# A change to a kernel

A Trainium2 kernel in raw Bass. Each change is traced through the code before it is run; then its result is given, and at the end why.

## The inputs

From the reference program:

~~~python
D_MODEL = 1024
BATCH = 1
SEQ = 1024
DEPTH = 2
GRID_W = 64
Q_BLOCK = 128
HEAD_DIM = 64
EPS = 1e-6
ROPE_THETA = 10000.0
A_HEADS = 8
A_KV_HEADS = 2
A_GROUPS = A_HEADS // A_KV_HEADS
A_Q = A_HEADS * HEAD_DIM
A_KV = A_KV_HEADS * HEAD_DIM
A_OUT = A_Q
B_HEADS = 8
B_NOPE = 64
B_ROPE = 32
B_V = 64
B_Q_LORA = 256
B_KV_LORA = 128
B_OUT = B_HEADS * B_V
C_HEADS = 16
C_KV_HEADS = 4
C_GROUPS = C_HEADS // C_KV_HEADS
C_Q = C_HEADS * HEAD_DIM
C_KV = C_KV_HEADS * HEAD_DIM
WINDOW = 128
EVEN_IN = A_Q + 2 * A_KV + A_OUT + B_Q_LORA + B_KV_LORA + B_ROPE + B_OUT
EVEN_MIX = A_OUT + B_OUT
ODD_IN = C_Q + 2 * C_KV + C_Q
ODD_MIX = C_Q
N_EVEN = (DEPTH + 1) // 2
N_ODD = DEPTH // 2
DEPTH_2 = 1
CHUNK = 64
D_MIX = D_MODEL
D_LRU = D_MIX // 2
LRU_BLOCKS = 8
LRU_BLOCK = D_LRU // LRU_BLOCKS
CONV_WIDTH = 4
LRU_C = 8.0
GLA_HEADS = 4
GLA_DV = (D_MIX - D_LRU) // GLA_HEADS
GLA_DK = GLA_DV // 2
GLA_K = GLA_HEADS * GLA_DK
GLA_V = GLA_HEADS * GLA_DV
GATE_RANK = 16
GATE_TAU = 16.0
def setup_inputs(seed=0):
    out = dict(first_inputs(seed))
    for name, value in second_inputs(seed + 1).items():
        if name != "x":
            out[name + "_2"] = value
    return out
def setup_inputs(seed=0):
    import zlib
    import numpy as np
    out = dict(_drawn_inputs(seed))
    spreads = {}
    factors = {'norm_w': 8.0,
     'a_q_norm': 8.0,
     'a_k_norm': 8.0,
     'b_q_lora_norm': 8.0,
     'b_kv_lora_norm': 8.0,
     'c_sink': 8.0,
     'norm1_2': 2.899,
     'lru_ba_2': 36.326,
     'lru_bi_2': 32.542,
     'gla_b_alpha_2': 8.0,
     'gla_norm_2': 6.818,
     'norm2_2': 4.29,
     'final_norm_2': 7.767,
     'conv_b_2': 3.217}
    for name, (base, spread) in spreads.items():
        noise = np.random.default_rng([zlib.crc32(name.encode()), seed]).standard_normal(out[name].shape)
        drawn = base * np.exp(spread * noise) if base else spread * noise
        out[name] = __import__('jax').numpy.asarray(drawn.astype(out[name].dtype))
    for name, factor in factors.items():
        out[name] = (out[name] * factor).astype(out[name].dtype)
    return out
~~~

## The kernel

This version passes the check below. Parts that the changes do not touch are left out, as marked.

~~~python
from contextlib import ExitStack
import numpy as np
import concourse.bass as bass
from concourse import mybir
F32 = mybir.dt.float32
F32R = mybir.dt.float32r
ALU = mybir.AluOpType
ACT = mybir.ActivationFunctionType
AX_X = mybir.AxisListType.X
P = 128
SEQ = 1024
DM = 1024
# ... lines 13 to 15 left out
HD = 64
# ... lines 17 to 19 left out
A_HEADS, A_KV = 8, 2
B_HEADS, B_NOPE, B_ROPE = 8, 64, 32
# ... lines 22 to 30 left out
E_Q, E_K, E_V, E_GA, E_CQ, E_CKV, E_KR, E_GB = 0, 512, 640, 768, 1280, 1536, 1664, 1696
O_Q, O_K, O_V, O_G = 0, 1024, 1280, 1536
S_LX, S_LG, S_Q, S_K, S_V, S_G, S_Z = 0, 512, 1024, 1280, 1536, 2048, 2560
def shape_constants():
    f = np.float32
# ... lines 36 to 51 stand in the diff
    row, col = tok // GRID_W, tok % GRID_W
    ar, ac = angles(row, HD // 2), angles(col, HD // 2)
    a64 = np.concatenate([ar, ar, ac, ac])
    ang_a = np.concatenate([a64, a64])
    at = angles(tok, B_ROPE)
    ang_b = np.tile(np.concatenate([at, at]), (4, 1))
    rel = np.arange(WIN)[None, :] - P - np.arange(P)[:, None]
    away = np.where(np.abs(rel) <= P, -np.abs(rel), -1e30).astype(f)
# ... lines 60 to 68 stand in the diff
        at += v.shape[1]
    return np.ascontiguousarray(np.concatenate([v.astype(f) for v in parts.values()], 1)), where
class Signal:
    def __init__(self, sem, known):
        self.sem, self.known, self.n, self.values = sem, known, 0, {}
    def up(self, *key, by=1):
        self.n += by
        self.values[key] = self.n
        return self.sem, by
    def landed(self, *key):
        return self.up(*key, by=16)
    def at(self, *key):
        return self.sem, (1 if self.known is None else self.known[key])
# ... lines 82 to 88 left out
    def up(self, *key):
        return self.chain.up(self.name, *key)
    def at(self, *key):
        return self.chain.at(self.name, *key)
def rows(i, n=P):
    return slice(i * n, (i + 1) * n)
def halves(h):
    return slice(h * HALF, (h + 1) * HALF)
def build(nc, d, where, known):
    pe, act, dve, pool, sp = nc.tensor, nc.scalar, nc.vector, nc.gpsimd, nc.sync
    ctx = ExitStack()
    signals = {}
    def signal(name):
        signals[name] = Signal(ctx.enter_context(nc.semaphore(name)), known[name] if known else None)
        return signals[name]
    BASE = 16512
    def place(name, kb, shape, dt=F32):
        return nc.alloc_sbuf_tensor_at(name, shape, dt, offset=BASE + int(kb * 1024))
    def const(name):
        a, n = where[name]
        return d["consts"][:, a:a + n]
    ps = ctx.enter_context(nc.psum_tensor("ps", [P, 8, HALF], F32))
    def pair(b, r=slice(0, P)):
        return ps[r, b:b + 2, :].rearrange("p b n -> p (b n)")
# ... lines 113 to 153 left out
    def cols(w, c0, m=P):
        v = w.rearrange("(k p) n -> p k n", p=P)
        return lambda dst: [(dst, v[:, :, c0:c0 + m])]
# ... lines 157 to 163 left out
    ev_act, ev_dve = signal("ev_act"), signal("ev_dve")
    def evicted(t):
        return (ev_act if tiles[t].gone == "act" else ev_dve).at(t)
    def sp_weights(t):
# ... lines 168 to 170 left out
        for dst, src in tiles[t].pieces(raw):
            sp.dma_start(dst, src).then_inc(*w_loaded[t % 2].landed(t))
# ... lines 173 to 185 left out
    def pe_feature(t, k, high, low):
# ... lines 187 to 192 left out
        for n, (wt, x) in enumerate(((wh, high), (wh, low), (wl, high))):
            for h in range(2):
                last = pe.matmul(ps[0:w.m, 2 * s + h, :], wt[:, k, :], x[:, k, halves(h)],
# ... lines 196 to 214 left out
    def act_evict(t, dst, func=ACT.Copy, scale=1.0):
        act.wait_ge(*w_used.at(t))
        act.activation(dst, pair(2 * (t % 2), slice(0, tiles[t].m)), func, scale=scale).then_inc(*ev_act.up(t))
# ... lines 218 to 220 left out
    EVEN_KR = tile(cols(even_in, E_KR, B_ROPE), m=B_ROPE)
    QK_ORDER = (4, 0, 1, 2, 3)
    EVEN_QK = [tile(cols(even_in, E_Q + i * P)) for i in QK_ORDER]
    EVEN_GATES = [tile(cols(even_in, c0 + i * P)) for i in range(4) for c0 in (E_GA, E_GB)]
    EVEN_PROJ = EVEN_LAT + [EVEN_V, EVEN_KR] + EVEN_QK + EVEN_GATES
    uq = d["b_w_uq"][0].rearrange("(k p) (h e) -> p k h e", p=P, e=B_NOPE + B_ROPE)
# ... lines 227 to 236 left out
    B_PARTS = [("n", 0), ("k", 0), ("r", 0), ("r", 1), ("n", 1), ("k", 1), ("n", 2), ("k", 2), ("n", 3), ("k", 3)]
    uk = d["b_w_uk"][0].rearrange("c h e -> c (h e)")
    B_PROJ = [tile(cols(uk, i * P), kt=1) if part == "k" else tile((nope if part == "n" else ropes)(i), kt=2)
# ... lines 240 to 265 left out
    def act_last_square(n, h, buffer=None, gain=1.0, made=sq_made, summed=sq_summed, at=FIRST):
        buffer, f = buffer or at.sq, DT - 1
        act.wait_ge(*summed.at(n, f - 2))
        act.activation(buffer[:, f % 2, halves(h)], at.x[:, f, halves(h)], ACT.Square, scale=gain).then_inc(*made.up(n, f, h))
    def dve_add_last_square(n, h, buffer=SQX, made=sq_made, summed=sq_summed):
# ... lines 271 to 273 left out
        dve.tensor_tensor(buffer[:, 2, halves(h)], buffer[:, 2, halves(h)], buffer[:, f % 2, halves(h)], ALU.add).then_inc(
# ... lines 275 to 277 left out
    def dve_add_square(n, f, buffer=SQX, made=sq_made, summed=sq_summed):
        dve.wait_ge(*made.at(n, f))
        dve.wait_ge(*summed.at(n, f - 1))
        dve.tensor_tensor(buffer[:, 2, :], buffer[:, 2, :], buffer[:, f % 2, :], ALU.add).then_inc(*summed.up(n, f))
# ... lines 282 to 295 left out
    def dve_inverse_root(n, sums, out):
        dve.tensor_scalar(MS[:, :], sums, 1.0 / DM, EPS, ALU.mult, ALU.add).then_inc(*ms_made.up(n))
        dve.wait_ge(*sr_made.at(n))
        dve.reciprocal(out[:, :], SR[:, :]).then_inc(*rc_made.up(n))
    def dve_spread(n, rc, at=FIRST, spot=None):
# ... lines 301 to 305 left out
    def pe_spread(n, at=FIRST, spot=None, bank=6):
# ... lines 307 to 313 left out
    def dve_normalize(n, gain, shift, turned=None, at=FIRST):
        dve.wait_ge(*spread_turned.at(turned or n))
        for f in range(DT + 1):
# ... lines 317 to 321 left out
            if f:
                p = f - 1
                dve.wait_ge(*n_high.at(n, p))
                dve.scalar_tensor_tensor(at.low[:, p, :], T1[:, p % 2, :], shift[:, p:p + 1] if shift is not None else 0.0,
                                         at.high[:, p, :].bitcast(F32), ALU.add, ALU.subtract).then_inc(*n_low.up(n, p))
    def act_normalize(n, shift, beside={}, at=FIRST):
        for f in range(DT):
# ... lines 329 to 331 left out
            act.activation(at.high[:, f, :], T1[:, f % 2, :], ACT.Identity,
                           bias=shift[:, f:f + 1] if shift is not None else 0.0).then_inc(*n_high.up(n, f))
# ... lines 334 to 341 left out
    def dve_last_residual(t, gate=None, at=FIRST):
        f = DT - 1
        dve.wait_ge(*w_used.at(t))
        for h in range(2):
            dve.scalar_tensor_tensor(at.x[:, f, halves(h)], ps[:, 2 * (t % 2) + h, :], gate[:, f:f + 1] if gate is not None else 1.0,
                                     at.x[:, f, halves(h)], ALU.mult, ALU.add).then_inc(*(ev_dve.up(t) if h else ev_dve.up(t, 0)))
    def dve_residual(t, f, gate=None, at=FIRST):
        dve.wait_ge(*w_used.at(t))
        dve.scalar_tensor_tensor(at.x[:, f, :], pair(2 * (t % 2)), gate[:, f:f + 1] if gate is not None else 1.0, at.x[:, f, :],
                                 ALU.mult, ALU.add).then_inc(*ev_dve.up(t))
# ... lines 352 to 381 left out
        for name, src, n in of:
# ... lines 383 to 399 left out
    mk_used, mk_summed, mod_made = signal("mk_used"), signal("mk_summed"), signal("mod_made")
    MOD_PARTS = [(0, 2), (1, 0), (1, 1), (1, 2)]
    def sp_mod_rows(n):
        (layer, part), k = MOD_PARTS[n // DT], n % DT
        if n >= 2:
            sp.wait_ge(*mk_used.at(n - 2))
        sp.dma_start(MKW[:, n % 2, :], d["ada_w"][layer, rows(k), part * DM:(part + 1) * DM]).then_inc(*mk_loaded[n % 2].landed(n))
    def dve_mod_rows(n):
# ... lines 408 to 410 left out
        if k:
            dve.wait_ge(*mk_used.at(n - 1))
            dve.scalar_tensor_tensor(MKA[:, :], w, c, MKA[:, :], ALU.mult, ALU.add).then_inc(*mk_used.up(n))
# ... lines 414 to 417 left out
    def pe_mod_sums(m):
        pe.wait_ge(*mk_used.at(DT * m + DT - 1))
        if m:
            pe.wait_ge(*mod_made.at("part", m - 1))
# ... lines 422 to 424 left out
    def dve_mod_part(m):
        layer, part = MOD_PARTS[m]
        c = slice(24 * layer + 8 * part, 24 * layer + 8 * part + 8)
        dve.wait_ge(*mk_summed.at(m))
        dve.tensor_tensor(MOD[:, c], ps[:, 6, 0:DT], col["ada_b"][:, c], ALU.add).then_inc(*mod_made.up("part", m))
        if part == 1:
            dve.wait_ge(*mod_made.at("part", m))
            dve_mod_gain(layer)
    def dve_mod_gain(layer):
        dve.scalar_tensor_tensor(GS[:, layer, :], MOD[:, 24 * layer + 8:24 * layer + 16], 1.0,
                                 col["norm_w"][:, 8 * layer:8 * layer + 8], ALU.add, ALU.mult).then_inc(
            *mod_made.up(layer, "gain"))
        dve.wait_ge(*mod_made.at(layer, "gain"))
    def sp_start():
        sp.dma_start(IDENT[:, :], const("ident")).then_inc(*ident_in.landed())
        for i in range(2):
            sp.dma_start(XIN[:, 4 * i:4 * i + 4, :], d["x"][0].rearrange("(t p) n -> p t n", p=P)[:, 4 * i:4 * i + 4, :]).then_inc(
                *x_in[i].landed())
        sp.wait_ge(*packs_clear.at())
        for i, (dst, src) in enumerate(packs):
            sp.dma_start(dst, src).then_inc(*packs_in.landed(i))
        for k in range(DT):
            if k >= 4:
                sp.wait_ge(*awk_used.at(k - 4))
            sp.dma_start(AWK[:, k % 4, :], d["ada_w"][0, rows(k), 0:2 * DM]).then_inc(*awk_loaded[k % 4].landed(k))
# ... lines 450 to 486 left out
    def dve_row_block(k):
# ... lines 488 to 493 left out
        elif k < DT - 1:
            dve.scalar_tensor_tensor(ACK[:, :], w, c, ACK[:, :], ALU.mult, ALU.add).then_inc(*awk_used.up(k))
        else:
            for half in range(2):
                n = slice(half * DM, (half + 1) * DM)
                dve.scalar_tensor_tensor(ACK[:, n], w[:, n], c, ACK[:, n], ALU.mult, ALU.add).then_inc(*awk_used.up(k, half))
# ... lines 500 to 502 left out
    def dve_start():
# ... lines 504 to 513 left out
        dve.tensor_scalar(MS[:, :], S1[:, :], 1.0 / DM, EPS, ALU.mult, ALU.add).then_inc(*ms_made.up(0))
# ... lines 515 to 527 left out
        dve.tensor_tensor(MOD[:, 0:16], ps[:, 4, 0:16], col["ada_b"][:, 0:16], ALU.add).then_inc(*mod_made.up(0, "sum", "first"))
        dve.wait_ge(*mod_made.at(0, "sum", "first"))
        dve_mod_gain(0)
    def dve_modulate():
        for f in range(DT + 1):
            if f < DT and f % 2:
# ... lines 534 to 536 left out
                dve.tensor_scalar(T1[:, f % 2, :], XN[:, f, :], GS[:, 0, f:f + 1], MOD[:, f:f + 1], ALU.mult,
                                  ALU.add).then_inc(*n_scaled.up(0, f))
# ... lines 539 to 545 left out
    def act_modulate():
        act.wait_ge(*mod_made.at(0, "gain"))
# ... lines 548 to 557 left out
            act.activation(HH[:, f, :], T1[:, f % 2, :], ACT.Copy).then_inc(*n_high.up(0, f))
    QKA = place("QKA", 47, [P, 5, SEQ])
    VA = place("VA", 67, [P, TT, P])
    KRS = place("KRS", 71, [P, SEQ], F32R)
# ... lines 562 to 568 stand in the diff
    CKH, CKL = place("CKH", 23, [P, 1, SEQ], F32R), place("CKL", 27, [P, 1, SEQ], F32R)
# ... lines 570 to 575 stand in the diff
    va_turned, va_copied, krs_high, krs_low = signal("va_turned"), signal("va_copied"), signal("krs_high"), signal("krs_low")
    lat_summed, lat_turned = signal("lat_pe").steps("summed", "turned")
# ... lines 578 to 587 stand in the diff
        sp_weights(EVEN_PROJ[2])
        sp.wait_ge(*x_copied.at(DT - 1))
        sp.dma_start(d["spill"], X[:, :, :]).then_inc(*x_spilled.landed(0))
        for j, t in enumerate(EVEN_PROJ):
            if 0 < j < len(EVEN_PROJ) - 2:
                sp_weights(t + 2)
# ... lines 594 to 604 stand in the diff
        g = (G if G is not None else RG0)[rows_, (r + 1) % 2, :]
        act.wait_ge(*w_used.at(t))
        if not square:
            act.activation(g, pair(2 * (t % 2), rows_), ACT.Copy, scale=gain).then_inc(*ev_act.up(t))
# ... lines 609 to 620 stand in the diff
        return last
    def pe_rope_turn(r):
        pe.wait_ge(*rope_spread.at(r))
        for n in range(TT):
            last = pe.transpose(pair(4)[:, rows(n)], RWD[:, rows(n)], IDENT[:, :])
        last.then_inc(*rope_turned.up(r))
    def dve_rope_norm(r):
        ms, sr, rc = (SMR[:, j, :] for j in range(3))
        dve.tensor_scalar(ms, ps[:, 4, 0:2 * TT], 1.0 / HD, EPS, ALU.mult, ALU.add).then_inc(*rope_ms.up(r))
# ... lines 630 to 632 left out
        dve.tensor_copy(RWD[:, :].rearrange("p (w n) -> p w n", n=HD),
                        rc.unsqueeze(2).to_broadcast([P, 2 * TT, HD])).then_inc(*rope_spread.up(r))
    def act_rope_root(r):
        act.wait_ge(*rope_ms.at(r))
# ... lines 637 to 643 stand in the diff
    def dve_rope_scale(r):
        dve.wait_ge(*rope_turned.at(r))
        dve.wait_ge(*rope_added.at(r))
        q = QKA[:, QK_ORDER[r], :]
        dve.tensor_tensor(q, q, pair(4), ALU.mult).then_inc(*rope_done.up(r))
    def pe_latent_sums(c):
        pe.wait_ge(*ev_act.at(EVEN_LAT[c]))
# ... lines 651 to 658 left out
    def pe_even_proj():
        def beside(j, k):
            r = j - 7
            if k == 1 and 0 <= r < 5:
                if r:
# ... lines 664 to 673 stand in the diff
            if j > 1:
                pe_tile(t, HH, HL, beside=lambda k: beside(j, k))
# ... lines 676 to 700 stand in the diff
        act.activation(LAT[:, c, :], pair(2 * (t % 2)), ACT.Copy).then_inc(*lat_copied.up(c))
        act.activation(SQ2[:, c, :], pair(2 * (t % 2)), ACT.Square).then_inc(*ev_act.up(t))
    def act_latent_roots():
        for n in range(2):
            act.wait_ge(*lat_ms.at(n))
            act.activation(SML[:, n, 1, :], SML[:, n, 0, :], ACT.Sqrt).then_inc(*lat_sr.up(n))
    def act_latent_highs():
        for j, hi in enumerate((CQH[:, 0, :], CQH[:, 1, :], CKH[:, 0, :])):
            act.wait_ge(*lat_scaled.at(j))
            act.activation(hi, LAT[:, j, :], ACT.Copy).then_inc(*lat_high.up(j))
    def act_even_proj():
# ... lines 712 to 714 left out
        for j, t in enumerate(EVEN_PROJ):
# ... lines 716 to 730 left out
            elif j == 17:
                act.wait_ge(*mk_summed.at(3))
                act_a_key(0)
                act_query(A, 0, 0)
                act_query(A, 0, 1)
# ... lines 736 to 741 left out
            elif j == 4:
                act_rope_copy(t, KR, 1.0, slice(0, B_ROPE), square=False)
            elif j < 10:
                r = j - 5
                if r:
                    act.wait_ge(*rope_added.at(r - 2))
                act_rope_copy(t, r, QKG[:, QK_ORDER[r]:QK_ORDER[r] + 1])
            else:
                i = j - 10
                act.wait_ge(*(rope_added.at(3) if i < 2 else rope_done.at(4)))
# ... lines 752 to 755 left out
    def dve_latent_sums():
# ... lines 757 to 759 left out
        dve.tensor_tensor(S1[:, :], ps[:, 4, 0:TT], S1[:, :], ALU.add).then_inc(*lat_ms.up("both"))
        dve.wait_ge(*lat_ms.at("both"))
        dve.tensor_scalar(SML[:, 0, 0, :], S1[:, :], 1.0 / B_QL, EPS, ALU.mult, ALU.add).then_inc(*lat_ms.up(0))
        dve.wait_ge(*lat_summed.at(2))
        dve.tensor_scalar(SML[:, 1, 0, :], ps[:, 6, 0:TT], 1.0 / B_KVL, EPS, ALU.mult, ALU.add).then_inc(*lat_ms.up(1))
# ... lines 765 to 770 left out
    def dve_latents():
        for j, (hi, lo, gain) in enumerate(((CQH[:, 0, :], CQL[:, 0, :], col["q_lora"][:, 0:1]),
# ... lines 773 to 776 left out
            dve.scalar_tensor_tensor(LAT[:, j, :], LAT[:, j, :], gain, pair(4 + 2 * (j // 2)), ALU.mult,
                                     ALU.mult).then_inc(*lat_scaled.up(j))
        for j, (hi, lo) in enumerate(((CQH[:, 0, :], CQL[:, 0, :]), (CQH[:, 1, :], CQL[:, 1, :]), (CKH[:, 0, :], CKL[:, 0, :]))):
            dve.wait_ge(*lat_high.at(j))
            dve.tensor_tensor(lo, LAT[:, j, :], hi.bitcast(F32), ALU.subtract).then_inc(*lat_low.up(j))
    def dve_even_proj():
        dve_modulate()
        dve.tensor_scalar(QKG[:, 0:4], col["a_q_norm"].to_broadcast([P, 4]), HD ** -0.5, None, ALU.mult)
# ... lines 785 to 791 stand in the diff
        for j in range(6, len(EVEN_PROJ)):
            r = j - 7
            if 1 <= r < 6:
                dve_rope_scale(r - 1)
            if 0 <= r < 5:
# ... lines 797 to 802 stand in the diff
                    dve.wait_ge(*krs_high.at(i))
                    dve.tensor_tensor(KRS[64 + 32 * i:96 + 32 * i, :], KRR[0:32, :], KRS[0:32, :].bitcast(F32),
                                      ALU.subtract).then_inc(*krs_low.up(i))
            for n in MOD_ROWS.get(j, ()):
# ... lines 807 to 812 left out
        for piece in range(2):
            rest_query(dve, A, 0, piece)
# ... lines 815 to 817 left out
    t_done, h_out, l_out, pv_done, ot_done, o2_done = (signal("t_done"), signal("h_out"), signal("l_out"),
                                                       signal("pv_done"), signal("ot_done"), signal("o2_done"))
# ... lines 820 to 828 left out
    N = A_HEADS * TT
# ... lines 830 to 833 left out
    A = Dense()
    A.QD1, A.QD2 = two("A_QD1", 3, 192, [P, SEQ]), two("A_QD2", 7, 196, [P, SEQ])
    A.VS = two("A_VS", 75, 200, [P, TT, P])
    A.KS = two("A_KS", 11, 31, [P, SEQ])
    A.OT, A.O2 = place("A_OT", 188, [P, 2, 2 * P]), place("A_O2", 190, [P, 2, 2 * P])
    A.PR = place("A_PR", 143.5, [P, 3, SEQ])
    A.PTH = [place("A_PTH0", 155.5, [P, TT, 2 * P], F32R), place("A_PTH1", 163.5, [P, TT, 2 * P], F32R)]
    A.PTL = [place("A_PTL0", 171.5, [P, TT, 2 * P], F32R), place("A_PTL1", 179.5, [P, TT, 2 * P], F32R)]
    A.RID = place("A_RID", 187.5, [P, 2, HD])
    A.tag = "A"
    A.q = lambda h: QKA[rows(h % 2, HD), h // 2, :]
    A.mix = lambda h: h // 2
    A.passes = lambda h: ((A.QD1[h % 2], A.KS[h // 4]), (A.QD2[h % 2], A.KS[h // 4]))
    A.v_of = lambda h: h // 4
    A.v_first = lambda h: h % 4 == 0
    A.values = lambda h: VA[:, :, rows(h // 4, HD)]
    B = Dense()
    QN, KN, QR = place("QN", 143.5, [P, 4, SEQ]), place("KN", 159.5, [P, 4, SEQ]), place("QR", 175.5, [P, 2, SEQ])
    VB = place("VB", 47, [P, TT, B_HEADS * HD])
    B.QD1, B.QD2 = two("B_QD1", 3, 15, [P, SEQ]), two("B_QD2", 7, 19, [P, SEQ])
    B.VS = two("B_VS", 35, 39, [P, TT, P])
    B.KS, B.QRS = two("B_KS", 11, 23, [P, SEQ]), two("B_QRS", 31, 27, [P, SEQ])
    B.OT, B.O2 = place("B_OT", 43, [P, 2, 2 * P]), place("B_O2", 45, [P, 2, 2 * P])
    B.PR = place("B_PR", 183.5, [P, 3, SEQ])
    B.PTH = [place("B_PTH0", 119.5, [P, TT, 2 * P], F32R), place("B_PTH1", 127.5, [P, TT, 2 * P], F32R)]
    B.PTL = [place("B_PTL0", 135.5, [P, TT, 2 * P], F32R), place("B_PTL1", 195.5, [P, TT, 2 * P], F32R)]
    B.RID = place("B_RID", 203.5, [P, 2, HD])
    B.tag = "B"
    B.q = lambda h: QN[rows(h % 2, HD), h // 2, :]
    B.mix = lambda h: 4 + h // 2
    B.passes = lambda h: ((B.QD1[h % 2], B.KS[h % 2]), (B.QD2[h % 2], B.KS[h % 2]), (B.QRS[h % 2], KRS))
    B.v_of = lambda h: h % 2
    B.v_first = lambda h: True
    B.values = lambda h: VB[:, :, rows(h, HD)]
# ... lines 868 to 870 left out
    def act_query(D, h, piece):
# ... lines 872 to 878 left out
        else:
            src, at = QR[rows(h % 4, 32), h // 4, :], rope_parts_of(h)[piece - 3]
            act.activation(D.QRS[h % 2][at:at + 32, :], src, ACT.Copy).then_inc(*r_high.up(g, h, piece - 3))
    def rest_query(eng, D, h, piece):
# ... lines 883 to 892 left out
        else:
            src, parts = QR[rows(h % 4, 32), h // 4, :], rope_parts_of(h)
            at = parts[piece - 1]
            eng.wait_ge(*r_high.at(g, h, 1))
            eng.tensor_tensor(D.QRS[h % 2][at:at + 32, :], src, D.QRS[h % 2][parts[0]:parts[0] + 32, :].bitcast(F32),
# ... lines 898 to 907 left out
    def pe_dense(D):
        g = D.tag
        for s in range(N + 4):
            if s < N:
# ... lines 912 to 921 left out
                for n, (qs, ks) in enumerate(passes):
                    for j in range(2):
                        last = pe.matmul(ps[:, b + j, :], qs[:, rows(q)], ks[:, halves(j)], start=(n == 0),
                                         stop=(n == len(passes) - 1))
                last.then_inc(*s_done.up(g, s))
            if 2 <= s < N + 2:
# ... lines 928 to 935 left out
            if s >= 4:
                p = s - 3 - s % 2
                pg, h = p // 2, p // 8
                if s % 2 == 0:
# ... lines 940 to 942 left out
                    if pg >= 2:
                        pe.wait_ge(*o2_done.at(g, pg - 2))
# ... lines 945 to 953 left out
    def dve_dense(D):
        g = D.tag
        for s in range(N + 6):
            if s < N:
# ... lines 958 to 960 left out
            if 2 <= s < N + 2:
# ... lines 962 to 964 left out
                for j in range(2):
                    dve.wait_ge(*h_out.at(g, p, j))
                    at = (slice(0, P), slice(4 * j, 4 * j + 4), rows(p % 2))
                    dve.tensor_tensor(D.PTL[p // 2 % 2][at], ps[:, 4 + j, :].rearrange("p (k n) -> p k n", k=4),
                                      D.PTH[p // 2 % 2][at].bitcast(F32), ALU.subtract).then_inc(*l_out.up(g, p, j))
            if 3 <= s < N + 2 and s % 2 == 1:
                pg = (s - 3) // 2
                c = slice(2 * (pg % 2), 2 * (pg % 2) + 2)
# ... lines 973 to 976 left out
            if s >= 7 and s % 2 == 1:
# ... lines 978 to 986 left out
                dve.tensor_tensor(D.O2[o, pg % 2, :], ps[0:HD, 6 + pg % 2, 0:2 * P], D.OT[o, pg % 2, :],
                                  ALU.add).then_inc(*o2_done.up(g, pg))
    def act_dense(D, beside=None):
        g = D.tag
        for s in range(N + 6):
            c = slice(s % 4, s % 4 + 1)
            if 2 <= s < N + 2:
# ... lines 994 to 1000 left out
            if s < N:
# ... lines 1002 to 1006 left out
            if s >= 6 and s % 2 == 0:
                pg = (s - 5) // 2
                act.wait_ge(*pv_done.at(g, pg))
                if pg >= 2:
                    act.wait_ge(*o2_done.at(g, pg - 2))
# ... lines 1012 to 1020 left out
    def pool_dense(D, beside=None):
        g = D.tag
        pool_values(D, 0)
        for s in range(N + 6):
            if 3 <= s < N + 2 and s % 2 == 1:
# ... lines 1026 to 1032 left out
            if s >= 7 and s % 2 == 1:
# ... lines 1034 to 1038 left out
                pool.wait_ge(*o2_done.at(g, pg))
# ... lines 1040 to 1055 left out
    def act_a_key(g):
# ... lines 1057 to 1059 left out
        act.activation(A.KS[g][rows(g, HD), :], QKA[rows(g, HD), 4, :], ACT.Copy).then_inc(*k_high.up("A", g))
    def dve_a_key(g):
        dve.wait_ge(*k_high.at("A", g))
        dve.tensor_tensor(A.KS[g][rows(1 - g, HD), :], QKA[rows(g, HD), 4, :], A.KS[g][rows(g, HD), :].bitcast(F32),
                          ALU.subtract).then_inc(*first_lows[1].up("A", g))
    def act_attention_a():
        def beside(s):
            if s in (16, 18):
                act_high(B_PROJ[(s - 16) // 2])
# ... lines 1069 to 1071 left out
        act_dense(A, beside)
    def dve_attention_a():
        dve_dense(A)
    def pe_attention_a():
        pe.wait_ge(*first_lows[1].at("A", 0))
        pe.wait_ge(*ev_act.at(EVEN_PROJ[-1]))
        pe_dense(A)
    def pool_attention_a():
        pool.wait_ge(*va_copied.at())
        def beside(s):
            if s in (18, 20):
                t = B_PROJ[(s - 18) // 2]
                pool_in_turn()
                pool_low(t)
                pool.wait_ge(*w_low.at(t))
            elif s == 22:
                pool.wait_ge(*uv_high.at())
                pool_in_turn()
# ... lines 1090 to 1096 stand in the diff
        for t in B_PROJ[:2]:
# ... lines 1098 to 1105 stand in the diff
        else:
            pe.wait_ge(*l_out.at("A", N - 1, t))
        for n, (c, w) in enumerate(((CKH, UVH), (CKL, UVH), (CKH, UVL))):
            last = pe.matmul(ps[:, 4 + t % 2, :], c[:, 0, rows(t)], w[:, :], start=(n == 0), stop=(n == 2))
        last.then_inc(*vb_done.up(t))
    def pe_b_proj():
        pe.wait_ge(*e_done.at("A", N - 1))
        pe.wait_ge(*uv_low.at())
# ... lines 1114 to 1126 stand in the diff
    def act_b_proj():
        for i, t in enumerate(B_PROJ):
            part, n = B_PARTS[i]
            if 1 <= i < len(B_PROJ) - 1:
                act_high(t + 1)
            if part == "n":
                act_evict(t, QN[:, n, :], scale=B_SCALE)
            elif part == "r":
                act_rope_copy(t, n, B_SCALE, square=False, G=BG)
# ... lines 1136 to 1146 left out
            if i == 7:
                act.wait_ge(*rope_added.at("B0"))
                act.wait_ge(*mixed.at("A", N // 2 - 1))
                act_query(B, 0, 3)
                act_query(B, 0, 4)
    def pool_b_proj():
        pool_in_turn()
        for t in B_PROJ[2:]:
            pool_low(t)
    def dve_b_proj():
        for piece in range(3):
# ... lines 1158 to 1170 stand in the diff
        def beside(s):
            if s == 16:
                act_high(EVEN_OUT[0])
        act_dense(B, beside)
    def dve_attention_b():
        dve_dense(B)
    def pe_attention_b():
        pe.wait_ge(*vb_copied.at(TT - 1))
        pe.wait_ge(*ev_act.at(B_PROJ[-1]))
        pe_dense(B)
    def pool_attention_b():
        pool.wait_ge(*vb_copied.at(TT - 1))
        pool.wait_ge(*w_used.at(B_PROJ[-1]))
# ... lines 1184 to 1189 left out
    def sp_even_out():
        sp.wait_ge(*rope_added.at("B1"))
        sp_weights(EVEN_OUT[0])
        sp.wait_ge(*mixed.at("B", N // 2 - 1))
        sp_weights(EVEN_OUT[1])
        sp.dma_start(X[:, :, :], d["spill"]).then_inc(*x_back.landed(0))
        for t in EVEN_OUT[2:]:
            sp_weights(t)
    def pe_even_out():
        pe.wait_ge(*e_done.at("B", N - 1))
# ... lines 1200 to 1207 left out
    def act_even_out():
        act.wait_ge(*mixed.at("B", N // 2 - 1))
# ... lines 1210 to 1216 left out
    def dve_even_out():
        dve.wait_ge(*mixed.at("B", N // 2 - 1))
# ... lines 1219 to 1240 left out
    def sp_odd_proj():
# ... lines 1242 to 1244 left out
        sp.dma_start(d["spill"], X[:, :, :]).then_inc(*x_spilled.landed(1))
        for i, t in enumerate(ODD_PROJ[3:]):
            sp_weights(t)
            if i == 0:
                sp.dma_start(AWAY[:, :], const("away")).then_inc(*c_tables.landed(0))
                sp.dma_start(SLOPE[:, :], const("slopes")).then_inc(*c_tables.landed(1))
                sp.dma_start(SINK[:, :], d["c_sink"][0:1, :].to_broadcast([P, C_HEADS])).then_inc(*c_tables.landed(2))
    def pe_odd_proj():
        pe_two_tiles(ODD_PROJ[0], ODD_PROJ[1], HH, HL, lambda k: n_low.at(1, k))
        for i, t in enumerate(ODD_PROJ):
            if i >= 2:
                pe_tile(t, HH, HL)
            if 4 <= i < 6:
                f = i - 4
                pe.wait_ge(*ev_act.at(ODD_KV[2 + f]))
# ... lines 1260 to 1301 left out
    def dve_odd_proj():
# ... lines 1303 to 1305 left out
        dve.tensor_scalar(SP8[:, 2, :], SP8[:, 1, :], 2.0, None, ALU.add).then_inc(*soft.up("two"))
# ... lines 1307 to 1314 left out
        for k in range(terms - 1, -1, -1):
# ... lines 1316 to 1318 left out
            dve.tensor_scalar(SP8[:, 6, :], SP8[:, 6, :], 1.0 / (2 * k + 1), None, ALU.add).then_inc(*soft.up("sum", k))
# ... lines 1320 to 1323 left out
        dve.scalar_tensor_tensor(SP8[:, 7, :], SP8[:, 6, :], 2.0, SP8[:, 7, :], ALU.mult, ALU.add).then_inc(*soft.up("plus"))
# ... lines 1325 to 1419 left out
    def pe_attention_c():
        pe.wait_ge(*vc_copied.at(1))
        pe.wait_ge(*ev_act.at(ODD_PROJ[-2]))
        for u in range(NU + 4):
            if u < NU:
                pe_c_scores(u)
            if u == 1:
                pe.wait_ge(*ev_act.at(ODD_PROJ[-1]))
# ... lines 1428 to 1614 left out
    def sp_odd_out():
# ... lines 1616 to 1619 left out
        sp.dma_start(X[:, :, :], d["spill"]).then_inc(*x_back.landed(1))
# ... lines 1621 to 1652 left out
    def dve_odd_out():
# ... lines 1654 to 1669 left out
        dve.tensor_scalar(RC2[:, :], ps[:, 4, 0:TT], EPS / DM, EPS * EPS, ALU.mult, ALU.add).then_inc(*rc_squared.up())
        dve.wait_ge(*rc_squared.at())
        dve.scalar_tensor_tensor(MS[:, :], ps[:, 5, 0:TT], 1.0 / DM, RC2[:, :], ALU.mult, ALU.add).then_inc(*ms_made.up("gained"))
# ... lines 1673 to 1705 left out
    def sp_second_proj():
        for j, t in enumerate(S_PROJ):
            sp_weights(t)
            if j == 1:
                sp.wait_ge(*bd_clear.at())
                for m, w in enumerate((d["lru_wa_2"], d["lru_wi_2"])):
                    for b in range(2):
                        sp.dma_start(BD[rows(b, HD), :, m, rows(b, HD)],
                                     w[0].rearrange("(t b) i n -> b i t n", b=2)[b]).then_inc(*bd_in.landed(m, b))
                sp.wait_ge(*wal_clear.at())
                sp.dma_start(WAL[P - 16:P, :], d["gla_w_alpha_2"][0]).then_inc(*gla_in.landed(0))
            if j == 4:
                sp.wait_ge(*x_updated.at(DT - 1))
                sp.dma_start(INS[:, :], const("inside")).then_inc(*gla_in.landed(1))
                sp.dma_start(d["spill"], X[:, :, :]).then_inc(*x_spilled.landed(2))
# ... lines 1721 to 1732 left out
    def pe_log_gates():
        pe.wait_ge(*gla_in.at(1))
        pe.wait_ge(*ev_act.at(S_Z16))
# ... lines 1736 to 1745 left out
    def pe_turn_values(f):
        pe.wait_ge(*ev_act.at(S_VAL[f]))
# ... lines 1748 to 1763 left out
    def pe_output(hd):
        f, hr = hd // 2, rows(hd % 2, HD)
        if hd < 2:
            pe.wait_ge(*state.at(NCH - 1, 1))
            pe.wait_ge(*ev_act.at(S_QRY[1]))
# ... lines 1769 to 1916 left out
    def dve_conv(t):
        w = col["conv_w"]
        dve.wait_ge(*ev_act.at(S_LRU[t]))
        if t:
            dve.wait_ge(*lru_ix.at(t - 1))
        dve.tensor_scalar(CV[:, :], LX[:, t % 2, 3:SEQ + 3], w[:, 12 + t:13 + t], col["conv_b"][:, t:t + 1], ALU.mult,
                          ALU.add).then_inc(*lru_conv.up(t, 3))
        for j in range(2, -1, -1):
            dve.wait_ge(*lru_conv.at(t, j + 1))
            dve.scalar_tensor_tensor(CV[:, :], LX[:, t % 2, j:SEQ + j], w[:, 4 * j + t:4 * j + t + 1], CV[:, :], ALU.mult,
                                     ALU.add).then_inc(*lru_conv.up(t, j))
    def dve_recurrent(t):
# ... lines 1929 to 1933 left out
        dve.scalar_tensor_tensor(E2[:, :], E2[:, :], 1.0, RG[:, :], ALU.add, ALU.mult).then_inc(*lru_sq.up(t))
    def dve_scan(t):
# ... lines 1936 to 1938 left out
        dve.tensor_tensor_scan(MIX[:, t, :], AG[:, :], IG[:, :], 0.0, ALU.mult, ALU.add).then_inc(*lru_h.up(t))
    def dve_decay(f):
# ... lines 1941 to 1945 left out
        dve.tensor_tensor_scan(BC[:, :], INS[:, :], LA[f][:, :], 0.0, ALU.mult, ALU.add).then_inc(*gla_bc.up(f))
# ... lines 1947 to 1951 left out
    def dve_keys(f):
        dve.wait_ge(*ev_act.at(S_KEY[f]))
# ... lines 1954 to 1974 left out
    def dve_output_norm(hd):
        small = SM[:, hd % 2, :, :]
        dve.wait_ge(*o_sums.at(hd))
        dve.tensor_scalar(small[:, 0, :], ps[:, 4 + 2 * (hd % 2), 0:TT], 1.0 / P, EPS, ALU.mult, ALU.add).then_inc(*o_ms.up(hd))
# ... lines 1979 to 1986 left out
    def dve_mix(f):
        dve.wait_ge(*ev_act.at(S_GATES[f]))
# ... lines 1989 to 2039 left out
    def sp_second_out():
# ... lines 2041 to 2043 left out
        sp.dma_start(LAST.x[:, 0:2, :], d["spill"][:, 0:2, :]).then_inc(*x_first.landed())
        sp.dma_start(LAST.x[:, 2:DT, :], d["spill"][:, 2:DT, :]).then_inc(*x_back.landed(2))
# ... lines 2046 to 2060 left out
        act_out_tiles(S_OUT, 3, more, at=LAST)
# ... lines 2062 to 2077 left out
        dve_last_residual(t, at=LAST)
# ... lines 2079 to 2083 left out
    NPAIR, NPROD, RING, HK, NPLAIN = D_FF // P, 7, 6, DT // 2, 2
# ... lines 2085 to 2088 left out
    WSR = place("WSR", 95, [P, RING, HK, P])
# ... lines 2090 to 2124 left out
    def sp_pair(j):
# ... lines 2126 to 2133 left out
        for g in range(2):
            sp.dma_start(WS[:, :, g, :], w[:, :, g * D_FF + j * P:g * D_FF + (j + 1) * P]).then_inc(*ws_loaded.landed(j, g))
    def sp_ffn():
        sp_pair(0)
        for j in range(NPAIR):
# ... lines 2139 to 2143 left out
            sp.dma_start(OW[:, :], d["w_ffn_out_2"][0][rows(j), :]).then_inc(*ow_loaded.landed(j))
# ... lines 2145 to 2151 left out
    def act_weight_high(j, o):
        q = at_use(j, o)
        if is_sum(j, o):
            act.wait_ge(*ws_sum.at(q))
            src = WSR[:, q % RING, :, :]
        else:
# ... lines 2158 to 2160 left out
            src = w_block(*plain_block(j, o))
        act.activation(WSH[:, q % RING, :, :], src, ACT.Copy).then_inc(*ws_high.up(q))
    def pool_weight_low(j, o):
        q = at_use(j, o)
        src = WSR[:, q % RING, :, :] if is_sum(j, o) else w_block(*plain_block(j, o))
        pool.wait_ge(*ws_high.at(q))
        pool.tensor_tensor(WSL[:, q % RING, :, :], src, WSH[:, q % RING, :, :].bitcast(F32), ALU.subtract).then_inc(*ws_low.up(q))
# ... lines 2168 to 2300 left out
        for i, dst in enumerate({M3: (CG[:, N2], CU[:, N2]), M5: (CG[:, N1],), M2: (CU[:, N1],)}[o]):
# ... lines 2302 to 2394 left out
    def dve_add(j, name, after, dst, a, b, op=ALU.add, copied=None, waits=()):
# ... lines 2396 to 2608 left out
def kernel(**inputs):
    import concourse.bacc as bacc
    from concourse.bass_utils import run_bass_kernel_spmd
    consts, where = shape_constants()
# ... lines 2613 to 2624 left out
~~~

## The check

Each version is built for the chip and then run in the instruction-level simulator with its race detector on. The run must end, and the outputs must be finite and agree with the reference within bounds. A version can fail by a data race, a semaphore race, a deadlock, NaN or inf, wrong values, a read of memory that it has not written, or a refusal by the build. The simulator fills memory that was never written with NaN and refuses most reads of bytes that still belong to an earlier tile. The race detector takes semaphore waits and drains, with what follows from them, as order. Queue order serves between TensorE's matmuls and transposes, except in the row-tile case below; on another engine it does not order a compute instruction's write after an earlier compute instruction's read, whatever the distance. It also counts as data races, when nothing orders them, two engines on one PSUM bank and 32-partition quadrant, reads included; two matmuls from different row tiles of one tiling mode into one bank and quadrant; and two Pool instructions in which different Q7 cores both read or both write the same 16 partitions, the cores being counted from each operand's start partition. A wait on an engine's compute instruction covers its earlier compute instructions. Most reads of SBUF or PSUM bytes last written under another tensor's name are refused, padding included.

## Change 1, to the kernel above

~~~diff
--- before.py
+++ after.py
@@ -36,16 +36,8 @@
     tok = np.arange(SEQ)
     ident = np.eye(P, dtype=f)
     blk64 = np.kron(np.eye(2), np.ones((HD, HD))).astype(f)
-    def swap(width):
-        h = width // 2
-        m = np.zeros((P, P), f)
-        for p in range(P):
-            q = p % width
-            if q < h:
-                m[p + h, p] = -1.0
-            else:
-                m[p - h, p] = 1.0
-        return m
+    def turned_sign(width):
+        return np.where(np.arange(P) % width < width // 2, -1.0, 1.0)[:, None]
     def angles(pos, dim):
         inv = (f(THETA) ** (-np.arange(0, dim, 2, dtype=f) / f(dim))).astype(f)
         return (pos.astype(f)[None, :] * inv[:, None]).astype(f)
@@ -60,9 +52,8 @@
     slopes = (2.0 ** (-8.0 * np.arange(1, C_HEADS + 1, dtype=f) / C_HEADS)).astype(f)
     slopes = np.tile(slopes[None, :], (P, 1))
     inside = np.tile((tok % CHUNK != 0).astype(f)[None, :], (P, 1))
-    parts = dict(ident=ident, blk64=blk64, swapA=swap(HD // 2), swapB=swap(B_ROPE),
-                 slopes=slopes, away=away, cosA=np.cos(ang_a), sinA=np.sin(ang_a),
-                 cosB=np.cos(ang_b), sinB=np.sin(ang_b), inside=inside)
+    parts = dict(ident=ident, blk64=blk64, slopes=slopes, away=away, cosA=np.cos(ang_a), sinA=np.sin(ang_a) * turned_sign(HD // 2),
+                 cosB=np.cos(ang_b), sinB=np.sin(ang_b) * turned_sign(B_ROPE), inside=inside)
     at, where = 0, {}
     for k, v in parts.items():
         where[k] = (at, v.shape[1])
@@ -562,7 +553,7 @@
     VFA = place("VFA", 75, [P, SEQ])
     RG0, COSA, RSQ = place("RG0", 79.5, [P, 2, SEQ]), place("COSA", 87.5, [P, SEQ]), place("RSQ", 91.5, [P, 2, SEQ])
     SINA, RT2, RWD = place("SINA", 99.5, [P, SEQ]), place("RT2", 103.5, [P, SEQ]), place("RWD", 107.5, [P, SEQ])
-    SWAPA, BLK, SWAPB = place("SWAPA", 43, [P, P]), place("BLK", 43.5, [P, P]), place("SWAPB", 79, [P, P])
+    BLK = place("BLK", 43.5, [P, P])
     COSB, SINB = place("COSB", 111.5, [P, SEQ]), place("SINB", 115.5, [P, SEQ])
     LAT, SQ2, WDL = place("LAT", 3, [P, 3, SEQ]), place("SQ2", 15, [P, 3, SEQ]), place("WDL", 27, [P, 2, SEQ])
     CQH, CQL = place("CQH", 35, [P, 2, SEQ], F32R), place("CQL", 15, [P, 2, SEQ], F32R)
@@ -570,6 +561,7 @@
     KRR = place("KRR", 31, [P, SEQ])
     tables_in = signal("tables_in")
     rope_mm, rope_turned = signal("rope_pe").steps("mm", "turned")
+    rope_swapped = [signal("rope_swapped0"), signal("rope_swapped1")]
     rope_copied, rope_sr = signal("rope_act").steps("copied", "sr")
     rope_ms, rope_rc, rope_spread, rope_parts, rope_added, rope_done = signal("rope_dve").steps(
         "ms", "rc", "spread", "parts", "added", "done")
@@ -578,10 +570,15 @@
     lat_copied, lat_sr, lat_high = signal("lat_act").steps("copied", "sr", "high")
     lat_ms, lat_rc, lat_spread, lat_scaled, lat_low = signal("lat_dve").steps("ms", "rc", "spread", "scaled", "low")
     qk_gains = signal("qk_gains")
-    KR = -1
+    KR, B_ROT = -1, 6
     MOD_ROWS = {6: range(0, 3), 7: range(3, 6), 8: range(6, 8), 9: range(8, 10), 10: range(10, 13), 11: range(13, 16),
                 12: range(16, 20), 13: range(20, 24), 14: range(24, 28), 15: range(28, 32)}
     MOD_SUMS = {(9, 6): 0, (12, 1): 1, (14, 1): 2, (16, 1): 3}
+    def sp_swap(r, src, dst, parts, width=16):
+        for b in range(parts // width):
+            sp.dma_start(dst[rows(b, width), :], src[rows(b ^ 1, width), :]).then_inc(*rope_swapped[r % 2].landed(r, b))
+    def swap_landed(r, parts, width=16):
+        return rope_swapped[r % 2].at(r, parts // width - 1)
     def sp_even_proj():
         sp_weights(EVEN_PROJ[0])
         sp_weights(EVEN_PROJ[1])
@@ -594,11 +591,17 @@
             if j == 0:
                 sp.wait_ge(*ack_summed.at(1))
                 sp.wait_ge(*n_low.at(0, DT - 1))
-                for i, (dst, n) in enumerate(((COSA, "cosA"), (SINA, "sinA"), (SWAPA, "swapA"), (BLK, "blk64"), (COSB, "cosB"),
-                                              (SINB, "sinB"), (SWAPB, "swapB"))):
+                for i, (dst, n) in enumerate(((COSA, "cosA"), (SINA, "sinA"), (BLK, "blk64"), (COSB, "cosB"), (SINB, "sinB"))):
                     sp.dma_start(dst[:, :], const(n)).then_inc(*tables_in.landed(i))
             if j == 5:
+                sp.wait_ge(*ev_act.at(EVEN_KR))
+                sp_swap(KR, RG0[:, (KR + 1) % 2, :], RT2, B_ROPE)
                 sp.wait_ge(*lat_low.at(2))
+            elif 6 <= j < 11:
+                r = j - 6
+                sp.wait_ge(*rope_copied.at(r))
+                sp.wait_ge(*rope_added.at(r - 1))
+                sp_swap(r, RG0[:, (r + 1) % 2, :], RT2, P)
             for n in MOD_ROWS.get(j, ()):
                 sp_mod_rows(n)
     def act_rope_copy(t, r, gain, rows_=slice(0, P), square=True, G=None):
@@ -609,12 +612,6 @@
             return
         act.activation(g, pair(2 * (t % 2), rows_), ACT.Copy, scale=gain).then_inc(*rope_copied.up(r))
         act.activation(RSQ[rows_, r % 2, :], pair(2 * (t % 2), rows_), ACT.Square).then_inc(*ev_act.up(t))
-    def pe_rope_swap(t, r, swap, rows_=slice(0, P), G=None):
-        g = (G if G is not None else RG0)[rows_, (r + 1) % 2, :]
-        pe.wait_ge(*ev_act.at(t))
-        for h in range(2):
-            last = pe.matmul(ps[rows_, 6 + h, :], swap[rows_, rows_], g[:, halves(h)], start=True, stop=True)
-        return last
     def pe_rope_norm(r):
         for n in range(TT):
             last = pe.matmul(ps[:, 4, 2 * n:2 * n + 2], RSQ[:, r % 2, rows(n)], BLK[:, 0:P:HD], start=True, stop=True)
@@ -637,7 +634,7 @@
         act.activation(SMR[:, 1, :], SMR[:, 0, :], ACT.Sqrt).then_inc(*rope_sr.up(r))
     def dve_rope_add(r, dst, cos, sin, rows_=slice(0, P)):
         g, t2 = RG0[rows_, (r + 1) % 2, :], RT2[rows_, :]
-        dve.tensor_tensor(t2, pair(6, rows_), sin[rows_, :], ALU.mult).then_inc(*rope_parts.up(r, 0))
+        dve.tensor_tensor(t2, t2, sin[rows_, :], ALU.mult).then_inc(*rope_parts.up(r, 0))
         dve.tensor_tensor(g, g, cos[rows_, :], ALU.mult).then_inc(*rope_parts.up(r, 1))
         dve.wait_ge(*rope_parts.at(r, 1))
         dve.tensor_tensor(dst, t2, g, ALU.add).then_inc(*rope_added.up(r))
@@ -664,10 +661,12 @@
                     pe.wait_ge(*rope_done.at(r - 1))
                 else:
                     pe.wait_ge(*va_copied.at())
+                pe.wait_ge(*ev_act.at(EVEN_QK[r]))
                 pe_rope_norm(r).then_inc(*rope_mm.up(r))
             elif (j, k) in MOD_SUMS:
                 m = MOD_SUMS[j, k]
-                pe.wait_ge(*rope_parts.at(2 if m == 0 else 4, 0))
+                if m == 0:
+                    pe.wait_ge(*lat_scaled.at(2))
                 pe_mod_sums(m)
         pe_two_tiles(EVEN_PROJ[0], EVEN_PROJ[1], HH, HL, lambda k: n_low.at(0, k))
         for j, t in enumerate(EVEN_PROJ):
@@ -676,25 +675,17 @@
             if 1 <= j < 4:
                 pe_latent_sums(j - 1)
             elif j == 4:
-                pe.wait_ge(*tables_in.at(6))
+                pe.wait_ge(*tables_in.at(4))
                 pe_latent_turn(0)
                 pe_latent_turn(1)
             elif j == 5:
-                pe.wait_ge(*lat_scaled.at(2))
-                pe_rope_swap(EVEN_KR, KR, SWAPB, slice(0, B_ROPE)).then_inc(*rope_mm.up(KR))
+                pe.wait_ge(*lat_scaled.at(1))
                 pe.wait_ge(*ev_act.at(EVEN_V))
                 for n in range(TT):
                     last = pe.transpose(pair(4)[:, rows(n)], VFA[:, rows(n)], IDENT[:, :])
                 last.then_inc(*va_turned.up())
-            elif 6 <= j < 12:
-                if j >= 7:
-                    pe_rope_turn(j - 7)
-                if j < 11:
-                    r = j - 6
-                    pe.wait_ge(*rope_parts.at(r - 1, 0))
-                    if r == 3:
-                        pe.wait_ge(*mod_made.at("part", 0))
-                    pe_rope_swap(EVEN_QK[r], r, SWAPA)
+            elif 7 <= j < 12:
+                pe_rope_turn(j - 7)
     def act_latent(c):
         t = EVEN_LAT[c]
         act.wait_ge(*w_used.at(t))
@@ -785,7 +776,8 @@
         dve.tensor_copy(QKG[:, 4:5], col["a_k_norm"]).then_inc(*qk_gains.up())
         dve_latent_sums()
         dve_latents()
-        dve.wait_ge(*rope_mm.at(KR))
+        dve.wait_ge(*tables_in.at(4))
+        dve.wait_ge(*swap_landed(KR, B_ROPE))
         dve_rope_add(KR, KRR[0:B_ROPE, :], COSB, SINB, slice(0, B_ROPE))
         dve.wait_ge(*va_turned.at())
         dve.tensor_copy(VA[:, :, :].rearrange("p t n -> p (t n)"), pair(4)).then_inc(*va_copied.up())
@@ -797,6 +789,7 @@
                 dve.wait_ge(*rope_mm.at(r))
                 dve_rope_norm(r)
                 dve.wait_ge(*rope_added.at(r - 1))
+                dve.wait_ge(*swap_landed(r, P))
                 dve_rope_add(r, QKA[:, QK_ORDER[r], :], COSA, SINA)
             if j == 13:
                 for i in range(2):
@@ -1090,7 +1083,7 @@
                 pool.tensor_tensor(UVL[:, :], UV[:, :], UVH[:, :].bitcast(F32), ALU.subtract).then_inc(*uv_low.up())
                 pool.wait_ge(*uv_low.at())
         pool_dense(A, beside)
-    BG, BT2 = place("BG", 63, [P, 2, SEQ]), place("BT2", 196, [P, SEQ])
+    BG, BT2 = place("BG", 63, [P, 2, SEQ]), place("BT2", 192, [P, 2, SEQ])
     B_SCALE = (B_NOPE + B_ROPE) ** -0.5
     VB_AFTER = 4
     def sp_b_proj():
@@ -1098,8 +1091,12 @@
             sp_weights(t)
         sp.wait_ge(*w_used.at(EVEN_PROJ[-1]))
         sp.dma_start(UV[:, :], d["b_w_uv"][0].rearrange("c h e -> c (h e)")).then_inc(*uv_in.landed())
-        for t in B_PROJ[2:]:
+        for i, t in enumerate(B_PROJ[2:], 2):
             sp_weights(t)
+            if 5 <= i < 7:
+                r = i - 5
+                sp.wait_ge(*ev_act.at(B_PROJ[2 + r]))
+                sp_swap(B_ROT + r, BG[:, (r + 1) % 2, :], BT2[:, r, :], P)
     def pe_b_values(t):
         if t >= 2:
             pe.wait_ge(*vb_copied.at(t - 2))
@@ -1114,13 +1111,6 @@
         for i, t in enumerate(B_PROJ):
             high, low = (CKH, CKL) if B_PARTS[i][0] == "k" else (CQH, CQL)
             pe_tile(t, high, low)
-            if 3 <= i < 5:
-                r = i - 3
-                if r == 0:
-                    pe.wait_ge(*o2_done.at("A", N // 2 - 1))
-                else:
-                    pe.wait_ge(*rope_parts.at("B0", 0))
-                pe_rope_swap(B_PROJ[2 + r], r, SWAPB, G=BG).then_inc(*rope_mm.up(f"B{r}"))
             if VB_AFTER <= i < VB_AFTER + 4:
                 pe_b_values(2 * (i - VB_AFTER))
                 pe_b_values(2 * (i - VB_AFTER) + 1)
@@ -1158,13 +1148,11 @@
             rest_query(dve, B, 0, piece)
         for r in range(2):
             g, dst = BG[:, (r + 1) % 2, :], QR[:, r, :]
-            dve.wait_ge(*rope_mm.at(f"B{r}"))
-            if r:
-                dve.wait_ge(*rope_added.at("B0"))
-            dve.tensor_tensor(BT2[:, :], pair(6), SINB[:, :], ALU.mult).then_inc(*rope_parts.up(f"B{r}", 0))
+            dve.wait_ge(*swap_landed(B_ROT + r, P))
+            dve.tensor_tensor(BT2[:, r, :], BT2[:, r, :], SINB[:, :], ALU.mult).then_inc(*rope_parts.up(f"B{r}", 0))
             dve.tensor_tensor(g, g, COSB[:, :], ALU.mult).then_inc(*rope_parts.up(f"B{r}", 1))
             dve.wait_ge(*rope_parts.at(f"B{r}", 1))
-            dve.tensor_tensor(dst, BT2[:, :], g, ALU.add).then_inc(*rope_added.up(f"B{r}"))
+            dve.tensor_tensor(dst, BT2[:, r, :], g, ALU.add).then_inc(*rope_added.up(f"B{r}"))
         for piece in (3, 4):
             rest_query(dve, B, 0, piece)
     def act_attention_b():
~~~

### Trace

1. The diff, hunk by hunk.
 - `swap` goes; `turned_sign` multiplies `sinA` and `sinB`; consts `swapA` and `swapB` go.
 - SWAPA and SWAPB places go; BLK stays at 43.5.
 - Two semaphores `rope_swapped[0..1]` are new.
 - `B_ROT = 6`, `sp_swap` and `swap_landed` are new.
 - `sp_even_proj`: five table DMAs, and swaps at j=5 and j=6..10 into RT2.
 - `pe_rope_swap` goes; `dve_rope_add` reads RT2 instead of `pair(6)`.
 - PE even phase: waits on `ev_act(EVEN_QK[r])`, `lat_scaled(2)` before mod sums 0, `tables_in.at(4)`, `lat_scaled.at(1)`.
 - DVE waits for tables and swaps.
 - BT2 becomes [P,2,SEQ] at 192; B swaps go to SP; the PE waits and matmuls for B rope go.

2. Is the rotation the same? The old matmul gave out[p] = -g[p+h] for p%width < h, and g[p-h] otherwise, with h = 16 in both uses (HD//2 = 32, B_ROPE = 32). `src[rows(b ^ 1, width), :]` swaps neighbouring 16-row blocks: rows 0..15 take 16..31 and back. The sign is -1 on the first half, and the [P,1] column broadcasts over [P,1024]. Equal.

3. Table indices: the tuple has entries 0..4, so `tables_in.at(4)` is the total. PE waits for it at j==4, before BLK is read at j=7. DVE waits for it before COSB, SINB, COSA, SINA.

4. Can the counts on `rope_swapped` mix? Sem 1 carries r=-1 (2 DMAs, to 32), r=1 (to 160), r=3 (288), r=7 (416). Sem 0 carries r=0,2,4,6 (128, 256, 384, 512). Several DMAs in flight share one semaphore, and the Trainium skill's DMA page warns that a partial count does not say which have landed. Here the only awaited value is the last of a group, the full total. The next group on that semaphore starts after `sp.wait_ge(*rope_added.at(r - 1))`, which DVE reaches past its wait on group r-2. Group 6 follows `ev_act.at(B_PROJ[2])`, after attention A, which needs the rotated queries. No mixing.

5. RT2 and RG0, first trip (KR). SP waits `ev_act.at(EVEN_KR)`; with square=False, `act.activation(g, ...)` raises exactly that. Two DMAs copy RG0 slot 0 rows 0..31 into RT2 rows 0..31. DVE waits the total, then writes t2 in place and g. Only rows 0:32 are read, all written under the name RT2. Earlier owners of 103.5..107.5 are in left-out lines; SP has passed `ack_summed.at(1)` and `n_low.at(0, DT - 1)`, on which the neighbouring SINA (99.5) and COSB (111.5) writes rely too.

6. Trip r=0: SP waits `rope_copied(0)` (ACT wrote slot 1) and `rope_added(-1)` (DVE finished reading RT2). Trip r=1: ACT overwrites slot 0 only after `rope_added.at(r - 2)`, past DVE's wait for the KR copy, so the DMA read is done. Trip r=4: `rope_added(3)`, slot 1; ACT's gates wait `rope_added(3)` or `rope_done(4)` as they did when PE read that slot. DVE's in-place multiply and the final add are separated by `rope_parts.at(r, 1)`, covering part 0.

7. Does the wait chain close on itself? SP at j=6+r has already issued weights up to tile 8+r, then needs `rope_added(r-1)`. DVE makes it in its trip j=6+r, needing `rope_mm(r-1)` from PE tile 6+r at k=1 (weights issued at SP j=4+r), and swap r-1 from SP j=5+r. All lie earlier. Mod rows: SP j=6 issues rows 0,1,2 after swap 0; row 2 needs `mk_used(0)`, which DVE makes in trip 6, before any rope wait of r=0. At j=7, rows 3..5 come after swap 1 is issued, and `rope_added(0)` needs only swap 0. At j=9, swap 3 needs `rope_added(2)`, from PE tile 9 k=1 and swap 2. At j=5, `ev_act(EVEN_KR)` comes from PE tile 4 and ACT j=4, before ACT's `rope_added(-1)` wait at j=6. No cycle in printed lines.

8. Removed PE waits. `rope_norm(r)` reads RSQ: the added `ev_act.at(EVEN_QK[r])` orders it, as the Square raises ev_act. Writing bank 4 needs `rope_done(r-1)` or `va_copied`, still there. The V transpose writes banks 4 and 5, last read for latents 0 and 1 through `pair(4 + 2 * (j // 2))`; `lat_scaled.at(1)` closes it. Latent 2 reads banks 6 and 7; mod sums 0 at (9,6) wait `lat_scaled.at(2)`. Sums 1..3 wait `mod_made.at("part", m - 1)`, so dropping the r==3 wait loses nothing: no swap writes bank 6 any more.

9. BT2 now spans 192..200 KB: A_QD1[1] is 192..196, A_QD2[1] 196..200. PE reads these up to head 7. SP writes after `ev_act.at(B_PROJ[2])`, which ACT raises after `w_used` of a PE tile queued behind `pe_dense(A)`; a wait covers PE's earlier reads, and those followed the ACT and DVE/Pool writers. A_O2 ends at 192 exactly. VS[1] starts at 200.

10. Later owners: B_PR is 183.5..195.5, so slot 2 (191.5..195.5) now overlaps BT2 slot 0; B_PTL1 (195.5..203.5) overlapped before. Can ACT fill PR early? A probability needs `s_done("B", s)`, whose third pass reads `B.QRS`. Its low part is made by `rest_query(dve, B, 0, piece)` after both rope trips on DVE. PE's wait for that is in left-out lines, but the operand is unusable without it. That puts PR behind `rope_added("B1")`.

11. B swaps: indices 2 and 3 of B_PARTS are r0 and r1, matching `B_PROJ[2 + r]`. ACT writes slot (n+1)%2 of BG, and SP reads the same. DVE gets ACT's order through SP's wait and the copy. SP at i=5 has weights 5 out and waits for tile 2; ACT's `rope_added.at("B0")` at i==7 needs only that swap. No cycle.

12. The PE wait `o2_done.at("A", N // 2 - 1)` vanished. Banks 6 and 7 are next written by B's first PV, where the o2 wait applies only for pg >= 2. Is A's last DVE read still ordered? PE's B scores consume DVE-made lows, queued after `dve_dense(A)`; that wait covers the earlier o2 adds, which followed ACT's OT copies. `pe_b_values` in banks 4 and 5 has its own `l_out` waits.

13. Legality: SBUF-to-SBUF plain fp32 DMAs from SP are HWDGE copies, partitions in dim 0. DVE operands start at partition 0. BT2 ends at 200 KB, below B_RID at 203.5.

14. Weighing: values, counts and waits agree in all printed lines. The riskiest access is the DMA write into BT2 over A_QD1[1], closed by `sp.wait_ge(*ev_act.at(B_PROJ[2 + r]))`. Remaining doubt lies in the unseen prior owner of RT2 and PE's unseen low waits. A pass is expected.

Verdict before the run: it passes the check (chance of passing: 83 in 100).

### Result

The version passed the check. It also gave the right result on a Trainium2 chip.

## Why change 1 passed

A near version failed with a semaphore race:

~~~text
SemaphoreRace: DVE (I-19200) waits for semaphore $148 rope_swapped >= 800, which can be met by SP (I-469) (incremented it to 688), SP (I-470) (incremented it to 704), SP (I-471) (incremented it to 720), SP (I-472) (incremented it to 736), SP (I-473) (incremented it to 752), SP (I-474) (incremented it to 768), SP (I-475) (incremented it to 784), SP (I-476) (incremented it to 800) and also by SP (I-471) (incremented it to 720), SP (I-472) (incremented it to 736), SP (I-473) (incremented it to 752), SP (I-474) (incremented it to 768), SP (I-475) (incremented it to 784), SP (I-476) (incremented it to 800), SP (I-481) (incremented it to 816), SP (I-482) (incremented it to 832): on hardware the wa [cut]
~~~

From that version to this one:

~~~diff
--- before.py
+++ after.py
@@ -562,5 +562,5 @@
     tables_in = signal("tables_in")
     rope_mm, rope_turned = signal("rope_pe").steps("mm", "turned")
-    rope_swapped = signal("rope_swapped")
+    rope_swapped = [signal("rope_swapped0"), signal("rope_swapped1")]
     rope_copied, rope_sr = signal("rope_act").steps("copied", "sr")
     rope_ms, rope_rc, rope_spread, rope_parts, rope_added, rope_done = signal("rope_dve").steps(
@@ -571,5 +571,5 @@
     lat_ms, lat_rc, lat_spread, lat_scaled, lat_low = signal("lat_dve").steps("ms", "rc", "spread", "scaled", "low")
     qk_gains = signal("qk_gains")
-    KR = -1
+    KR, B_ROT = -1, 6
     MOD_ROWS = {6: range(0, 3), 7: range(3, 6), 8: range(6, 8), 9: range(8, 10), 10: range(10, 13), 11: range(13, 16),
                 12: range(16, 20), 13: range(20, 24), 14: range(24, 28), 15: range(28, 32)}
@@ -577,7 +577,7 @@
     def sp_swap(r, src, dst, parts, width=16):
         for b in range(parts // width):
-            sp.dma_start(dst[rows(b, width), :], src[rows(b ^ 1, width), :]).then_inc(*rope_swapped.landed(r, b))
+            sp.dma_start(dst[rows(b, width), :], src[rows(b ^ 1, width), :]).then_inc(*rope_swapped[r % 2].landed(r, b))
     def swap_landed(r, parts, width=16):
-        return rope_swapped.at(r, parts // width - 1)
+        return rope_swapped[r % 2].at(r, parts // width - 1)
     def sp_even_proj():
         sp_weights(EVEN_PROJ[0])
@@ -1097,5 +1097,5 @@
                 r = i - 5
                 sp.wait_ge(*ev_act.at(B_PROJ[2 + r]))
-                sp_swap(f"B{r}", BG[:, (r + 1) % 2, :], BT2[:, r, :], P)
+                sp_swap(B_ROT + r, BG[:, (r + 1) % 2, :], BT2[:, r, :], P)
     def pe_b_values(t):
         if t >= 2:
@@ -1149,5 +1149,5 @@
         for r in range(2):
             g, dst = BG[:, (r + 1) % 2, :], QR[:, r, :]
-            dve.wait_ge(*swap_landed(f"B{r}", P))
+            dve.wait_ge(*swap_landed(B_ROT + r, P))
             dve.tensor_tensor(BT2[:, r, :], BT2[:, r, :], SINB[:, :], ALU.mult).then_inc(*rope_parts.up(f"B{r}", 0))
             dve.tensor_tensor(g, g, COSB[:, :], ALU.mult).then_inc(*rope_parts.up(f"B{r}", 1))
~~~

The place it could most easily have broken is the pair of swaps in `sp_b_proj`. Between group 6 and group 7, the only wait of SP in the printed lines is for `ev_act.at(B_PROJ[2 + r])`, an ACT eviction; `sp_weights(t)` also stands between them, with its first lines left out. The message below shows that nothing there makes SP wait until group 6 has landed, so DMAs of both groups of 8 can be in flight.

The near version put every swap on one `rope_swapped`. Recounted: 2 × 16 + 5 × 8 × 16 = 672, so B0 runs from 688 to 800, B1 from 816. The message says DVE's wait for 800 can be met by all eight of B0 (I-469 to I-476), or by six of them plus I-481 and I-482. The wait then does not prove that B0's rows are in `BT2`.

This version keeps `rope_swapped[r % 2]` with `B_ROT = 6`: group 6 waits for 512 on one semaphore, group 7 for 416 on the other. In the even phase `sp.wait_ge(*rope_added.at(r - 1))` also orders successive groups. Within a group only the full total is awaited.

The rule stands in the message, and in the Trainium skill's DMA page: two DMAs in flight on one semaphore can fill each other's count. The near version on a chip: not run.

The trace in hindsight. The forecast was right. Step 4 decided it: it set groups 6 and 7 on different semaphores, and its totals 512 and 416 recount correctly. It argued the order only for group 6; group 7 follows r=3 on its semaphore and closes in the same way. Step 14 named the `BT2` overlay as riskiest instead.



Steps 5, 10 and 12 rested partly on left-out lines: the earlier owner of `RT2`, PE's wait for B's lows, and the DVE order after `dve_dense(A)`. The pass leaves no race reported there in the simulator. The chip run gave the right result, which does not by itself prove those orders.

To carry over. When a change moves work onto DMAs that share a semaphore, list each group and check that the next group on that semaphore is ordered after the wait for the earlier group's full count, or after the increments which that wait counts. Where two groups can be in flight and a wait takes only the earlier group's count, check that they count on different semaphores.
